# A change to a kernel

A Trainium2 kernel in raw Bass. Each change is traced through the code before it is run; then its result is given, and at the end why.

## The inputs

From the reference program:

~~~python
D_MODEL = 1024
BATCH = 1
SEQ = 256
DEPTH = 2
DEC_BATCH = 8
DEC_SEQ = 4
PAST_LEN = 1024
PAGE_SIZE = 128
N_EVEN = (DEPTH + 1) // 2
N_ODD = DEPTH // 2
HD_A = 64
D_A = D_MODEL // 2
H_A = D_A // HD_A
MOBA_BLOCK = 256
MOBA_TOPK = 3
Q_CHUNK = 16
N_BUCKETS = 32
MAX_DISTANCE = 128
C_CONV = D_MODEL // 2
CONV_W = 31
D_IN_EVEN = 3 * D_A + 2 * C_CONV
D_MIX_EVEN = D_A + C_CONV
D_GM = D_MODEL
GM_CHUNK = 128
G_C = 8
CG = D_GM // G_C
N_MEM = 256
H_X = 4
HD_X = D_MODEL // H_X
N_EXPERTS = 16
N_GROUPS = 4
EPG = N_EXPERTS // N_GROUPS
TOP_K = 2
D_FF = 512
ALPHA = (2 * DEPTH) ** 0.25
BETA = (8 * DEPTH) ** -0.25
LN_EPS = 1e-5
kernel_name = 'hybrid_moba_conv_gmlp_moe_decoder_step'
~~~

The reference program's inputs, by name, type and shape:

~~~text
x_prompt: float32 [1, 256, 1024]
x_sample: float32 [8, 4, 1024]
cache_k: float32 [1, 80, 128, 8, 64]
cache_v: float32 [1, 80, 128, 8, 64]
state_conv: float32 [1, 8, 30, 512]
cache_mem_k: float32 [2, 8, 256, 4, 256]
cache_mem_v: float32 [2, 8, 256, 4, 256]
page_table: int32 [8, 8]
mem_prompt: float32 [1, 256, 1024]
rel_bias: float32 [32, 8]
w_in_even: float32 [1, 1024, 2560]
conv_w: float32 [1, 31, 512]
conv_b: float32 [1, 512]
conv_ln_g: float32 [1, 512]
conv_ln_b: float32 [1, 512]
w_out_even: float32 [1, 1024, 1024]
w_in_odd: float32 [1, 1024, 2048]
sgu_ln_g: float32 [1, 1024]
sgu_ln_b: float32 [1, 1024]
sgu_w: float32 [1, 8, 128, 128]
sgu_b: float32 [1, 8, 128]
w_out_odd: float32 [1, 1024, 1024]
w_xq: float32 [2, 1024, 1024]
w_xkv: float32 [2, 1024, 2048]
w_xo: float32 [2, 1024, 1024]
w_router: float32 [1024, 16]
router_bias: float32 [16]
w_exp_gate: float32 [2, 16, 1024, 512]
w_exp_up: float32 [2, 16, 1024, 512]
w_exp_down: float32 [2, 16, 512, 1024]
ln_g: float32 [2, 3, 1024]
ln_b: float32 [2, 3, 1024]
~~~

## The kernel

This version passes the check below. Parts that the changes do not touch are left out, as marked.

~~~python
from contextlib import ExitStack
import numpy as np
import concourse.bass as bass
from concourse import mybir
ALU = mybir.AluOpType
ACT = mybir.ActivationFunctionType
X = mybir.AxisListType.X
F32 = mybir.dt.float32
I32 = mybir.dt.int32
BF16 = mybir.dt.bfloat16
P = 128
D = 1024
SEQ = 256
DB, DS = 8, 4
NTOK = SEQ + DB * DS
S0 = SEQ
DEPTH = 2
PAST, PAGE = 1024, 128
NPAGE = PAST // PAGE
# ... lines 20 to 22 left out
NB_BUCKET, MAXDIST = 32, 128
NMEM, HX, HDX = 256, 4, 256
NE, NG, EPG, DFF = 16, 4, 4, 512
FT = D // P
ALPHA = (2 * DEPTH) ** 0.25
# ... lines 28 to 30 left out
SLOTS = 6
KSTEPS, XSTEPS = 16, 8
PROMPT_SCORES_AFTER, PROMPT_VALUES_AFTER, MEMORY_VALUES_AFTER = 1, 10, 5
# ... lines 34 to 45 stand in the diff
def bucket(n):
    n = np.maximum(n, 0)
    half = NB_BUCKET // 2
# ... lines 49 to 52 left out
def shape_constants():
    c = np.zeros((P, NCONST), np.float32)
    c[:, C_ID:C_ID + P] = np.eye(P)
    row = np.arange(P)
# ... lines 57 to 68 left out
    c[32:, C_ONCE + 32:C_ONCE + 48] = 0
    c[:, C_LIMIT:C_LIMIT + NFURTHER] = CAP * np.arange(1, NFURTHER + 1) + 0.5
    c[:, C_PLACE:C_PLACE + NE] = CAP * np.arange(NE)
# ... lines 72 to 77 stand in the diff
        t[32 * j + bucket(n)[n >= 0], T_OH4 + np.arange(380)[n >= 0]] = 1
        k = np.arange(PAST)
# ... lines 80 to 84 left out
def unit_order():
# ... lines 86 to 89 left out
    for l in range(DEPTH):
# ... lines 91 to 96 left out
        u += [("memK", l, g, h) for g in range(2) for h in range(2)]
        u += [("memV", l, g, t) for g in range(2) for t in range(2)]
# ... lines 99 to 105 stand in the diff
def tile_order():
    t = []
    def add(stage, n, owners):
        t.extend((stage, i, owners[i % len(owners)]) for i in range(n))
# ... lines 110 to 150 left out
    for l in range(DEPTH):
# ... lines 152 to 190 left out
        if l + 1 < DEPTH:
            t.append((f"mk{l + 1}", 0, "s"))
        add(f"router{l}", 1, "s")
        add(f"xtok{l}", 6, "s")
# ... lines 195 to 201 stand in the diff
    return t
# ... lines 203 to 205 left out
def build(nc, x_prompt, x_sample, cache_k, cache_v, state_conv, cache_mem_k, cache_mem_v, page_table,
# ... lines 207 to 212 left out
    UIDX = {u: i for i, u in enumerate(units)}
# ... lines 214 to 222 left out
    with ExitStack() as ctx:
        def sb(name, shape, dt=F32):
            return ctx.enter_context(nc.sbuf_tensor(name, shape, dt))
# ... lines 226 to 235 stand in the diff
        parT = sb("parT", [P, FT, 14])
        cparT = sb("cparT", [P, 4, 34])
        wrt = sb("wrt", [P, FT, NE])
# ... lines 239 to 244 left out
        psS = ctx.enter_context(nc.psum_tensor("psS", [P, 2, 512], F32))
        psN = ctx.enter_context(nc.psum_tensor("psN", [P, 512], F32))
        psV = ctx.enter_context(nc.psum_tensor("psV", [P, 512], F32))
        def view(off, *shape):
            n = int(np.prod(shape))
            v = arena[:, off:off + n]
            if len(shape) == 2:
                return v.rearrange("p (a b) -> p a b", b=shape[1])
# ... lines 253 to 260 stand in the diff
        prow = view(1536, 1024)
# ... lines 262 to 267 left out
        xtok = view(7168, 3, 1024)
# ... lines 269 to 273 left out
        kT = view(12472, 4, NTOK)
        vtok = view(13624, 3, 512)
# ... lines 276 to 282 stand in the diff
        tab16 = rs[:, 0:190].bitcast(BF16)
# ... lines 284 to 295 left out
        XPT = view(10240, 2, 512)
# ... lines 297 to 306 stand in the diff
        PICK = view(11664, 3, NE)
        MORE = view(11712, NE)
        BASE = view(11728, NE)
        SCAN = view(11744, NE)
        ROW = view(11760, 2, 3)
        WT = view(11766, 2, 3)
        IDX = arena[:, 11772:11778].bitcast(I32).rearrange("p (a b) -> p a b", b=3)
# ... lines 314 to 316 left out
        STEPI, LASTI = arena[:, 11812:11844].bitcast(I32), arena[:, 11844:11845].bitcast(I32)
        STATS = view(11848, 3, 2, 6)
        MV = view(11884, 3, 2)
        VE, SD, RS, NM = (view(11890 + 3 * i, 3) for i in range(4))
        ones = view(11904, P)
# ... lines 322 to 332 stand in the diff
        vT = view(0, 8, NTOK)
# ... lines 334 to 338 left out
        rows_of = [P, P, DB * DS]
        def dram(name, *shape):
            return nc.dram_tensor(name, shape, F32, kind="Internal").ap()
        by_slot = dram("by_slot", NROW, D)
        unit_in = [sem(f"unit_in{i}") for i in range(SLOTS)]
        values_used = sem("values_used")
        acc_full = sem("acc_full")
# ... lines 346 to 363 left out
        scores_read = sem("scores_read")
# ... lines 365 to 383 left out
        mem_in = [sem(f"mem_in{l}") for l in range(DEPTH)]
        qx_ready = sem("qx_ready")
# ... lines 386 to 401 stand in the diff
        norm_ready = sem("token_norm_ready")
# ... lines 403 to 406 left out
        y_left = sem("y_left")
# ... lines 408 to 413 stand in the diff
                self.h = sem(f"{tag}_h")
                self.turned = sem(f"{tag}_h_turned")
                self.ht = sem(f"{tag}_ht")
                self.down = sem(f"{tag}_down")
# ... lines 418 to 425 stand in the diff
        out_even = sem("out_even")
        out_mem = sem("out_mem")
        out_rest = sem("out_rest")
# ... lines 429 to 431 left out
        def slot_rows(c):
            return bass.ds(nc.s_assert_within(CAP * c, 0, NROW - CAP,
                                              skip_runtime_bounds_check_because="there are at most NCHUNK chunks"), CAP)
        def ACC(stage, i):
            return acc[:, TIDX[stage, i] % NACC, :]
        def full(eng, stage, i):
            eng.wait_ge(acc_full, FILLED[TIDX[stage, i] + 1])
# ... lines 439 to 441 left out
        def bank_free(pe, stage, i):
            n = TIDX[stage, i] - NACC
            while n >= 0 and OWNER[n] == "-":
                n -= NACC
            if n >= 0:
                pe.wait_ge(*emptied_by(n))
        def evacuated(eng, stage, i):
            eng.wait_ge(*emptied_by(TIDX[stage, i]))
# ... lines 450 to 452 left out
        def owned(who, stage, n):
# ... lines 454 to 466 stand in the diff
            return 8 * turn_of(nth)
# ... lines 468 to 484 left out
        def slot_free(sp, u):
            if u < SLOTS:
# ... lines 487 to 493 stand in the diff
                full(sp, *READER[k])
        block = ctx.enter_context(nc.Block())
        @block.sync
        def _(sp):
            sp.dma_start(xtok[:, 0:2, :], x_prompt[0].rearrange("(t p) d -> p t d", p=P)).then_inc(in_x, 16)
            sp.dma_start(xtok[0:32, 2, :], x_sample.rearrange("b s d -> (b s) d")).then_inc(in_x, 16)
            sp.dma_start(pages[:, :], page_table.rearrange("(a b) n -> a (b n)", a=1)).then_inc(in_pages, 16)
            def mat(w, n):
                return w[:, 512 * n:512 * n + 512].rearrange("(k p) n -> p k n", p=P)
            def load(u, dst8):
                kind = units[u]
                s = unit_in[u % SLOTS]
                if kind[0] in "KV":
                    cache = cache_k if kind[0] == "K" else cache_v
                    _, g, c = kind
                    for b4 in range(4):
                        for t in range(2):
                            at = (4 * g + b4) * NPAGE + 2 * c + t
                            page = sp.value_load(pages[0:1, at:at + 1], min_val=0, max_val=NPHYS - 1)
                            sp.dma_start(dst8[:, 2 * b4 + t, :],
                                         cache[0, bass.ds(page, 1)].rearrange("a t h d -> (a t) (h d)")).then_inc(s, 16)
                    return
                if kind[0] == "memK":
                    _, l, g, h = kind
                    d4 = slot(u).rearrange("p (b t n) -> p b t n", b=4, t=2)
                    for b4 in range(4):
                        rows = cache_mem_k[l, 4 * g + b4].rearrange("(t p) h d -> p t (h d)", p=P)
                        sp.dma_start(d4[:, b4], rows[:, :, 512 * h:512 * h + 512]).then_inc(s, 16)
                    return
                if kind[0] == "memV":
                    _, l, g, t = kind
                    d4 = slot(u).rearrange("p (b n) -> p b n", b=4)
                    for b4 in range(4):
                        rows = cache_mem_v[l, 4 * g + b4].rearrange("(t p) h d -> p t (h d)", p=P)
                        sp.dma_start(d4[:, b4], rows[:, t, :]).then_inc(s, 16)
# ... lines 529 to 533 left out
                else:
                    _, l, n = kind
                    src = mat({"out": (w_out_even, w_out_odd)[l][0], "xkv": w_xkv[l], "xq": w_xq[l],
                               "xo": w_xo[l]}[kind[0]], n)
                sp.dma_start(dst8, src).then_inc(s, 16)
            u = 0
            while u < len(units):
                if units[u] == ("K", 0, 0):
                    sp.wait_ge(in_pages, 16)
                if u == UIDX["V", 0, 0] + SLOTS:
                    sp.wait_ge(kt_read, KSTEPS)
                    sp.dma_start(memtok[0], mem_prompt[0].rearrange("(t p) d -> p t d", p=P)).then_inc(mem_in[0], 16)
                if units[u][0] != "moe":
                    slot_free(sp, u)
                    load(u, slot(u).rearrange("p (k n) -> p k n", k=8))
# ... lines 549 to 578 stand in the diff
                return pe.matmul(out, lhsT, rhs, start=first, stop=last)
            def project(stage, u, rhs, j0, ready=None, cols=NTOK, order=tuple(range(8))):
                W = slot(u).rearrange("p (k n) -> p k n", k=8)
                arrived(pe, u)
                for j in range(4):
# ... lines 584 to 589 left out
                    last.then_inc(acc_full, 1)
            def mean_tile(stage, zz, w1, n, ready):
# ... lines 592 to 595 left out
                last.then_inc(acc_full, 1)
            pe.wait_ge(in_const, 16)
            pe.wait_ge(in_x, 32)
            for i in range(8):
# ... lines 600 to 603 left out
                last.then_inc(acc_full, 1)
# ... lines 605 to 609 left out
            W = slot(2).rearrange("p (k n) -> p k n", k=8)
# ... lines 611 to 806 left out
            def cross(l):
# ... lines 808 to 905 left out
                for i in range(4):
# ... lines 907 to 912 left out
                    last.then_inc(acc_full, 1)
                if l + 1 < DEPTH:
                    memory_turned(l + 1)
# ... lines 916 to 941 stand in the diff
                bank_free(pe, f"router{l}", 0)
                for t, r in enumerate(rows_of):
# ... lines 944 to 948 left out
                last.then_inc(acc_full, 1)
                for i in range(6):
                    t, half = i // 2, i % 2
# ... lines 952 to 955 left out
                    last.then_inc(acc_full, 1)
# ... lines 957 to 960 left out
                for t in (3, 0, 1, 2):
                    for s_ in range(min(t + 1, 3)):
                        last = mm(R[:, NE * t:NE * t + NE], cst[:, C_BEFORE:C_BEFORE + P] if s_ == t else ones,
                                  MASK[:, s_, :], s_ == 0, s_ == min(t, 2))
# ... lines 965 to 1020 stand in the diff
                        bank_free(pe, f"xf{l}", f)
                        for t, r in enumerate(rows_of):
# ... lines 1023 to 1025 left out
                        last.then_inc(acc_full, 1)
            for l in range(DEPTH):
                if l:
# ... lines 1029 to 1033 left out
                    mean_tile("vvar", mixT, ones_d[:, :], 8, lambda k: pe.wait_ge(sq_v, k // 2 + 1))
                    pe.wait_ge(w_masked, 1)
                    for i in range(2):
# ... lines 1037 to 1039 left out
                        last.then_inc(acc_full, 1)
# ... lines 1041 to 1045 left out
                    last.then_inc(acc_full, 1)
                    for i in range(6):
                        t, half = i // 2, i % 2
# ... lines 1049 to 1080 left out
        def evac(eng, who, stage, n, body):
            for i in owned(who, stage, n):
                full(eng, stage, i)
                body(i, ACC(stage, i)).then_inc(emptied[who], 1)
# ... lines 1085 to 1092 left out
        def common(eng, who):
            copy, scale = copier(eng, who), scaler(eng, who)
            def rows(i):
                return P if i < 2 else 32
            def xkt(l, i):
                for n in (4 * i + 1, 4 * i + 3):
                    if OWNER[TIDX[f"xkt{l}", n]] != who:
# ... lines 1100 to 1106 stand in the diff
            def kt(i, between=lambda n: None):
                for n in (4 * i + 1, 4 * i + 3):
                    full(eng, "kt", n)
                    if i >= 2:
                        eng.wait_ge(kt_read, i - 1)
                    copy(KT[:, i % 2, n % 4 - 1:n % 4 + 1, :], two_banks("kt", n)).then_inc(emptied[who], 1)
                    between(n)
            def cnew_left(l):
                eng.wait_ge(out_rest, 16 * (5, 6)[l])
            return dict(
# ... lines 1117 to 1130 left out
                mk=lambda l: evac(eng, who, f"mk{l}", 4, lambda i, a: copy(
# ... lines 1132 to 1135 left out
                mktok=lambda l: cnew_left(l) or evac(eng, who, f"mktok{l}", 4, lambda i, a: copy(
                    mktok[l][:, i // 2, 512 * (i % 2):512 * (i % 2) + 512], a)),
                xq=lambda l: evac(eng, who, f"xq{l}", 8, lambda i, a: scale(qT[:, i, :], a[:, 0:NTOK], HDX ** -0.5)),
# ... lines 1139 to 1147 stand in the diff
        def sample_rows(eng, who, g):
            copy = copier(eng, who)
            full(eng, f"pvt{g}", 0)
# ... lines 1151 to 1157 left out
            ins.then_inc(emptied[who], 1)
        def ptpo(eng, who, table, l=None):
            copy = copier(eng, who)
# ... lines 1161 to 1180 left out
        def _(dve):
            steps = [0]
            def link(ins):
                steps[0] += 1
                ins.then_inc(dve_step, 1)
                dve.wait_ge(dve_step, steps[0])
# ... lines 1187 to 1338 left out
            for l in range(DEPTH):
# ... lines 1340 to 1401 left out
                def mem_rows(g):
                    dve.wait_ge(values_used, 8 + 4 * l + 2 * g + 2)
                    dve.tensor_copy(XPV[:, 1, :], psN[:, :]).then_inc(xpv_ready, 1)
# ... lines 1405 to 1424 left out
                if l + 1 < DEPTH:
                    cm["memT"](l + 1)
# ... lines 1427 to 1432 stand in the diff
                sc, sel, cmp_ = RT[:, 48:96], RT[:, 96:144], RT[:, 144:336]
# ... lines 1434 to 1473 left out
                dve.tensor_tensor(POS, R[:, 0:48].rearrange("p (t e) -> p t e", t=3),
                                  BASE.unsqueeze(1).to_broadcast([P, 3, NE]), ALU.add).then_inc(emptied["v"], 1)
                evacuated(dve, f"rank{l}", 0)
                link(dve.tensor_tensor(POS, POS, MASK, ALU.mult))
# ... lines 1478 to 1492 stand in the diff
                link(dve.reciprocal(mx, mx))
                link(dve.tensor_tensor(COMB, tmp.rearrange("p (t e) -> p t e", t=3),
                                       mx.unsqueeze(2).to_broadcast([P, 3, NE]), ALU.mult))
                for pick in range(2):
# ... lines 1497 to 1528 stand in the diff
                    dve.wait_ge(gathered[t], 32 * (l + 1))
                    link(dve.scalar_tensor_tensor(out=YA[0:r, t, :], in0=YA[0:r, t, :], scalar=WT[0:r, 0, t:t + 1],
                                                  in1=XTOK[0:r, t, :], op0=ALU.mult, op1=ALU.add))
# ... lines 1532 to 1563 left out
        def _(act):
# ... lines 1565 to 1657 left out
            for l in range(DEPTH):
# ... lines 1659 to 1697 left out
                def mem_rows(g):
                    act.wait_ge(values_used, 8 + 4 * l + 2 * g + 2)
                    act.activation(XPV[:, 0, :], psV[:, :], ACT.Copy).then_inc(xpv_ready, 1)
# ... lines 1701 to 1717 left out
                    .then_inc(emptied["s"], 1)
# ... lines 1719 to 1742 stand in the diff
                    act.wait_ge(var_ready, 3 * l + t + 1)
# ... lines 1744 to 1751 left out
                if l + 1 < DEPTH:
                    evac(act, "s", f"xf{l}", 8, lambda f, a: act.activation(
                        xT[:, f, :], a[:, 0:NTOK], ACT.Identity, bias=parT[:, f, 3 * l + 8:3 * l + 9],
                        scale=parT[:, f, 3 * l + 2:3 * l + 3]))
        @block.gpsimd
        def _(pool):
# ... lines 1758 to 1767 left out
            pool.dma_start(rbias[:, :], router_bias.rearrange("(a e) -> a e", a=1).to_broadcast([P, NE])).then_inc(in_misc, 16)
# ... lines 1769 to 1787 left out
            pool.dma_start(new_conv_prompt[0, 0], cnew[0:30, 0, :]).then_inc(out_rest, 16)
            pool.dma_start(new_conv_sample[0, :, 26:30, :], cnew[0:32, 1, :]).then_inc(out_rest, 16)
# ... lines 1790 to 1806 left out
            for l in range(DEPTH):
                if l:
                    evacuated(pool, "vtok", 4), evacuated(pool, "vtok", 5)
# ... lines 1810 to 1848 stand in the diff
                    for pick, to in ((0, YA), (1, YB)):
                        pool.indirect_dma_start(to[0:r, t, :], None, by_slot,
                                                bass.IndirectOffsetOnAxis(IDX[0:r, pick, t:t + 1], 0)).then_inc(gathered[t], 16)
                if l == 0:
# ... lines 1853 to 1860 left out
                    pool.tensor_copy(W4R, W4.unsqueeze(2).to_broadcast([DS, 8, DB, DS])).then_inc(w_masked, 1)
# ... lines 1862 to 1872 left out
            pool.dma_start(y_prompt[0].rearrange("(t p) d -> p t d", p=P), YA[:, 0:2, :]).then_inc(out_rest, 16)
            pool.dma_start(y_sample.rearrange("b s d -> (b s) d"), YA[0:32, 2, :]).then_inc(out_rest, 16)
# ... lines 1875 to 1884 left out
def kernel(**inputs):
# ... lines 1886 to 1892 left out
    for name in _INS + list(consts):
        a = _np.ascontiguousarray(inputs[name] if name in inputs else consts[name])
        arrays[f"in_{name}"] = a
        args.append(nc.dram_tensor(f"in_{name}", a.shape, _mybir.dt.from_np(a.dtype), kind="ExternalInput").ap())
    for i, shape in enumerate(_OUTS):
        args.append(nc.dram_tensor(f"out_{i}", shape, _mybir.dt.float32, kind="ExternalOutput").ap())
# ... lines 1899 to 1901 left out
~~~

## The check

Each version is built for the chip and then run in the instruction-level simulator with its race detector on. The run must end, and the outputs must be finite and agree with the reference within bounds. A version can fail by a data race, a semaphore race, a deadlock, NaN or inf, wrong values, a read of memory that it has not written, or a refusal by the build. The simulator fills memory that was never written with NaN and refuses most reads of bytes that still belong to an earlier tile.

## Change 1, to the kernel above

~~~diff
--- before.py
+++ after.py
@@ -34,12 +34,12 @@
 UNIT = 8 * 512
 NACC = 4
 C_ID, C_OWN, C_IDX, C_FIRST, C_TRI = 0, 128, 192, 196, 200
-C_BEFORE, C_ONCE, C_LIMIT, C_PLACE, C_BLOCK, C_REP = 216, 344, 392, 400, 416, 448
-NCONST = 480
+C_BEFORE, C_ONCE, C_LIMIT, C_PLACE, C_BLOCK, C_REP, C_ROW = 216, 344, 392, 400, 416, 448, 480
+NCONST = 512
 CAP = 32
 NCHUNK = NE + (2 * NTOK - NE) // CAP
 NROW = CAP * NCHUNK
-NXT = -(-NROW // P)
+SETS = 3
 NFURTHER = -(-NTOK // CAP) - 1
 T_OH4, T_OHS = 0, 380
 NTABLE = 380 + PAST + DB * DS
@@ -72,6 +72,7 @@
     r = np.arange(32)
     c[:32, C_BLOCK:C_BLOCK + 32] = (r[:, None] // 4 == r[None, :] // 4) & (r[:, None] <= r[None, :])
     c[:4, C_REP:C_REP + 32] = np.tile(np.eye(4), 8)
+    c[:, C_ROW:C_ROW + CAP] = np.arange(CAP)
     t = np.zeros((P, NTABLE), np.float32)
     for j in range(4):
         n = np.arange(380) - 252 + 128 - j
@@ -99,7 +100,7 @@
         u += [("xo", l, n) for n in range(2)]
         if l + 1 < DEPTH:
             u += [("xkv", l + 1, n) for n in range(2)]
-        u += [("moe", l, n) for n in range(3 * NE)]
+        u += [("moe", l, n) for n in range(SLOTS)]
         if l + 1 < DEPTH:
             u += [("xkv", l + 1, n) for n in range(2, 4)]
     return u
@@ -195,7 +196,6 @@
         add(f"rank{l}", 1, "v")
         if l + 1 < DEPTH:
             t += [(f"mk{l + 1}", n, "s") for n in (1, 2, 3)]
-        add(f"xg{l}", 2 * NXT, "vs")
         if l + 1 < DEPTH:
             add(f"mv{l + 1}", 4, "s")
             add(f"xf{l}", 8, "vs")
@@ -226,10 +226,8 @@
         def sem(name):
             return ctx.enter_context(nc.semaphore(name))
         ring = sb("ring", [P, SLOTS, UNIT])
-        xT = sb("xT", [P, FT, NTOK])
-        zT = sb("zT", [P, FT, NTOK])
-        mixT = sb("mixT", [P, FT, NTOK])
-        qT = sb("qT", [P, FT, NTOK])
+        feats = sb("feats", [P, 4 * FT * NTOK])
+        xT, zT, mixT, qT = (feats[:, FT * NTOK * i:FT * NTOK * (i + 1)].rearrange("p (f m) -> p f m", f=FT) for i in range(4))
         arena = sb("arena", [P, 17408])
         cst = sb("cst", [P, NCONST])
         ones_d = sb("ones_d", [P, P])
@@ -253,8 +251,6 @@
             if len(shape) == 3:
                 return v.rearrange("p (a b c) -> p a b c", b=shape[1], c=shape[2])
             return v
-        def flat(t, a, b):
-            return t.rearrange("p f m -> p (f m)")[:, 0:a * b].rearrange("p (a b) -> p a b", b=b)
         ident = cst[:, C_ID:C_ID + P]
         KT = view(0, 8, 512).rearrange("p (s b) m -> p s b m", s=2)
         tab = view(0, NTABLE)
@@ -276,7 +272,6 @@
         SBIAS = view(15160, 1024)
         OBIAS = view(16184, 2, 32)
         PTP = view(16248, 2, 384)
-        NOUGHT = SBIAS
         RB4 = view(17016, 32)
         SBL = view(17048, 128)
         ucmp = std[:, 0:128].rearrange("p (f m) -> p f m", f=4)
@@ -297,10 +292,9 @@
         QX = [arena[:, a:a + 2048].rearrange("p (b f m) -> p b f m", f=8, m=32) for a in (11264, 4096)]
         MKT = [[view(13312, 4, 512), view(15360, 4, 512)], [view(2048, 4, 512), view(15104, 4, 512)]]
         memtok = [view(2048, 2, 1024), view(8448, 2, 1024)]
-        XE = view(0, FT, NROW)
+        EXTRA = [arena[:, 0:UNIT], arena[:, UNIT:2 * UNIT], feats[:, 2 * FT * NTOK:2 * FT * NTOK + UNIT]]
         YA, YB = view(0, 3, 1024), view(3072, 3, 1024)
         XTOK = view(8448, 3, 1024)
-        XROWS = [flat(b, 2, 1024) for b in (zT, mixT, qT)]
         POS = view(11520, 3, NE)
         COMB = view(11568, 3, NE)
         MASK = view(11616, 3, NE)
@@ -322,11 +316,14 @@
         OVER = view(12032, NE, NFURTHER)
         RT = arena[:, 12128:12128 + 672]
         work = zT.rearrange("p f m -> p (f m)")
-        XS = work[:, 0:256].rearrange("p (f m) -> p f m", m=CAP)
-        SG = work[:, 256:512]
-        H = work[:, 512:768]
-        HT = work[:, 768:896].rearrange("p (j m) -> p j m", j=2)
-        YS = work[0:CAP, 896:1920]
+        XS = work[:, 0:256].rearrange("p (j m) -> p j m", j=2)
+        XR = work[:, 256:512]
+        SG = work[:, 512:768]
+        H = work[:, 768:1024]
+        HT = work[:, 1024:1152].rearrange("p (j m) -> p j m", j=2)
+        YS = work[:, 1152:1664]
+        PT, EQA, EQB = (work[:, 1664 + 96 * i:1760 + 96 * i].rearrange("p (t m) -> p t m", m=CAP) for i in range(3))
+        LEFT = work[:, 1952:1958].rearrange("p (a b) -> p a b", b=3)
         W4 = arena[0:DS, 10496:10528].rearrange("p (g t) -> p g t", g=8)
         W4R = arena[0:DS, 10528:10784].rearrange("p (g b t) -> p g b t", g=8, b=DB)
         GAMMA, BETA = view(12800, 1024), view(13824, 1024)
@@ -386,16 +383,11 @@
         comb_ready = sem("comb_ready")
         ranks_ready = sem("ranks_ready")
         scores_set = sem("router_scores_set")
-        slots_ready = sem("slots_ready")
-        scattered = sem("scattered")
-        nought = sem("nought_set")
-        slots_zero = sem("slots_zero")
-        rows_in = [sem(f"rows_in{i}") for i in range(3)]
+        extra_in = [sem(f"extra_in{i}") for i in range(3)]
         ones_ready = sem("rank_ones_ready")
         steps_ready = sem("steps_ready")
         x_scaled = sem("x_scaled")
-        gate_up_used = sem("gate_up_used")
-        down_used = sem("down_used")
+        expert_used = sem("expert_used")
         gathered = [sem(f"gathered{t}") for t in range(3)]
         var_ready = sem("token_var_ready")
         sd_ready = sem("token_sd_ready")
@@ -408,6 +400,11 @@
         y_right = sem("y_right")
         class Chunks:
             def __init__(self, tag):
+                self.table = sem(f"{tag}_table")
+                self.compared = sem(f"{tag}_compared")
+                self.picked = sem(f"{tag}_picked")
+                self.rows_out = sem(f"{tag}_rows_out")
+                self.rows_turned = sem(f"{tag}_rows_turned")
                 self.rows = sem(f"{tag}_x_rows")
                 self.gate_up = sem(f"{tag}_gate_up")
                 self.silu = sem(f"{tag}_silu")
@@ -418,8 +415,6 @@
                 self.y = sem(f"{tag}_y")
                 self.stored = sem(f"{tag}_y_stored")
         chunks = [Chunks(f"chunk{l}") for l in range(DEPTH)]
-        def matrix_done(sp, j, n):
-            sp.wait_ge((gate_up_used, gate_up_used, down_used)[j], n)
         g_in = sem("gmlp_in")
         w_masked = sem("w_masked")
         mixed = sem("mixed")
@@ -454,13 +449,19 @@
             return [i for i in range(n) if OWNER[TIDX[stage, i]] == who]
         def slot(u):
             return ring[:, u % SLOTS, :]
-        LANDED = []
+        def experts_in(j):
+            return -(-(NE - j // 3) // SETS)
+        LANDED, BEFORE = [], []
         total = [0] * SLOTS
         for n, k in enumerate(units):
-            total[n % SLOTS] += 16 * (8 if k[0] in "KV" else 4 if k[0][:3] == "mem" else 1)
+            BEFORE.append(total[n % SLOTS])
+            total[n % SLOTS] += 16 * (8 if k[0] in "KV" else 4 if k[0][:3] == "mem" else experts_in(k[2]) if k[0] == "moe" else 1)
             LANDED.append(total[n % SLOTS])
-        def arrived(eng, u, more=0):
-            eng.wait_ge(unit_in[u % SLOTS], LANDED[u] + more)
+        def arrived(eng, u):
+            eng.wait_ge(unit_in[u % SLOTS], LANDED[u])
+        def place(l, p, j):
+            u = UIDX["moe", l, 3 * p + j] if p < 2 else None
+            return (slot(u), unit_in[u % SLOTS], BEFORE[u]) if p < 2 else (EXTRA[j], extra_in[j], 16 * experts_in(6) * l)
         def turn_of(nth):
             return 2 * (nth // 3) + nth % 3
         def xr(nth):
@@ -487,7 +488,8 @@
                 return
             k = units[u - SLOTS]
             if k[0] == "moe":
-                matrix_done(sp, k[2] % 3, NE * k[1] + k[2] // 3 + 1)
+                p = k[2] // 3
+                sp.wait_ge(expert_used, NE * k[1] + p + 1 + SETS * (experts_in(3 * p) - 1))
             elif k[0] in ("V", "memV"):
                 sp.wait_ge(values_used, 4 * k[1] + k[2] + 1 if k[0] == "V" else 8 + 4 * k[1] + 2 * k[2] + k[3] + 1)
             else:
@@ -549,30 +551,26 @@
                     u += 1
                     continue
                 l = units[u][1]
-                def expert_pair(i, first):
-                    for j in range(6):
-                        if first:
-                            slot_free(sp, u + j)
-                        else:
-                            matrix_done(sp, j % 3, NE * l + j // 3 - 1 + 2 * i)
-                        e = 2 * i + j // 3
-                        w = (w_exp_gate, w_exp_up, w_exp_down)[j % 3]
-                        k = 8 if j % 3 < 2 else 4
-                        sp.dma_start(slot(u + j).rearrange("p (k n) -> p k n", k=k),
-                                     w[l, bass.ds(e, 1)].rearrange("a (k p) n -> p (a k) n", p=P))\
-                          .then_inc(unit_in[(u + j) % SLOTS], 16)
-                expert_pair(0, True)
-                sp.wait_ge(scattered, 16 * 6 * (l + 1))
-                for n in range(3):
-                    sp.dma_start(XROWS[n], by_slot[256 * n:256 * n + 256].rearrange("(t p) d -> p t d", p=P))\
-                      .then_inc(rows_in[n], 16)
-                full(sp, f"xg{l}", 3)
-                sp.dma_start(XROWS[0], by_slot[768:1024].rearrange("(t p) d -> p t d", p=P)).then_inc(rows_in[0], 16)
-                full(sp, f"xg{l}", 5)
-                sp.dma_start(XROWS[1][0:NROW - 1024, 0, :], by_slot[1024:NROW]).then_inc(rows_in[1], 16)
-                with sp.Fori(1, NE // 2) as i:
-                    expert_pair(i, False)
-                u += 3 * NE
+                def expert(e, p, n):
+                    for j in range(3):
+                        where, landed, _ = place(l, p, j)
+                        w = (w_exp_gate, w_exp_up, w_exp_down)[j]
+                        sp.dma_start(where.rearrange("p (k n) -> p k n", k=(8, 8, 4)[j]),
+                                     w[l, bass.ds(e, 1)].rearrange("a (k p) n -> p (a k) n", p=P)).then_inc(landed, 16)
+                for p in range(2):
+                    for j in range(3):
+                        slot_free(sp, u + 3 * p + j)
+                    expert(p, p, 0)
+                full(sp, f"var{3 * l + 1}", 0)
+                sp.wait_ge(out_mem, 32 * (l + 1))
+                expert(2, 2, 0)
+                with sp.Fori(1, NE // SETS) as n:
+                    for p in range(SETS):
+                        sp.wait_ge(expert_used, NE * l + 1 + p + SETS * (n - 1))
+                        expert(SETS * n + p, p, n)
+                sp.wait_ge(expert_used, NE * l + NE - SETS)
+                expert(NE - 1, 0, NE // SETS)
+                u += SLOTS
         @block.tensor
         def _(pe):
             def mm(out, lhsT, rhs, first, last):
@@ -916,26 +914,37 @@
                 mean_tile(f"var{nth}", mixT, ones_d[:, :], 8, lambda k: pe.wait_ge(squared, 4 * turn_of(nth) + k // 2 + 1))
                 if l + 1 < DEPTH:
                     memory_keys(l + 1, (0,))
+            def pick(S, c):
+                pe.wait_ge(S.table, c + 1)
+                for t in range(3):
+                    for q in range(4):
+                        last = mm(psN[32 * q:32 * q + 32, 0:256], PT[:, t, :], XTOK[:, t, 256 * q:256 * q + 256], t == 0, t == 2)
+                last.then_inc(S.picked, 1)
+            def turn_picked(S, c):
+                pe.wait_ge(S.rows_out, c + 1)
+                for j in range(2):
+                    last = pe.transpose(psN[:, P * j:P * j + P], XR[:, P * j:P * j + P], ident)
+                last.then_inc(S.rows_turned, 1)
             def gate_and_up(S, c, Wg, Wu):
                 pe.wait_ge(S.rows, c + 1)
                 for k in range(8):
                     for q in range(4):
-                        last = mm(psS[32 * q:32 * q + 32, 0, 0:256], XS[:, k, :],
+                        last = mm(psS[32 * q:32 * q + 32, 0, 0:256], XS[:, k % 2, 32 * (k // 2):32 * (k // 2) + 32],
                                   (Wg, Wu)[q // 2][:, k, 256 * (q % 2):256 * (q % 2) + 256], k == 0, k == 7)
                 last.then_inc(S.gate_up, 1)
             def turn_h(S, c):
                 pe.wait_ge(S.h, c + 1)
+                pe.wait_ge(S.y, c + 1)
                 for j in range(2):
-                    last = pe.transpose(psN[:, P * j:P * j + P], H[:, P * j:P * j + P], ident)
+                    last = pe.transpose(psV[:, P * j:P * j + P], H[:, P * j:P * j + P], ident)
                 last.then_inc(S.turned, 1)
             def down(S, c, Wd):
-                pe.wait_ge(S.y, c + 1)
                 pe.wait_ge(S.ht, c + 1)
                 for k in range(4):
                     for q in range(4):
                         last = mm(psV[32 * q:32 * q + 32, 0:256], HT[:, k % 2, 32 * (k // 2):32 * (k // 2) + 32],
                                   Wd[:, k, 256 * q:256 * q + 256], k == 0, k == 3)
-                return last.then_inc(S.down, 1)
+                last.then_inc(S.down, 1)
             def mark(signal):
                 mm(acc[0:32, 3, 511:512], ident[:, 0:32], ident[:, 0:1], True, True).then_inc(signal, 1)
             def experts(l):
@@ -965,56 +974,35 @@
                 last.then_inc(acc_full, 1)
                 if l + 1 < DEPTH:
                     memory_keys(l + 1, (1, 2, 3))
-                for i in range(2 * NXT):
-                    t, half = i // 2, i % 2
-                    r = min(P, NROW - P * t)
-                    if half == 0 and t % 2 == 0:
-                        pe.wait_ge(rows_in[t // 2 % 3], 16 * (1 + t // 6 + (2 * l if t // 2 % 3 < 2 else l)))
-                    bank_free(pe, f"xg{l}", i)
-                    for f in range(4):
-                        at = 512 * half + P * f
-                        last = pe.transpose(ACC(f"xg{l}", i)[:, P * f:P * f + r], XROWS[t // 2 % 3][0:r, t % 2, at:at + P],
-                                            ident[0:r, 0:r])
-                    last.then_inc(acc_full, 1)
-                for i in range(2 * NXT):
-                    evacuated(pe, f"xg{l}", i)
+                S = chunks[l]
+                pick(S, 0)
+                turn_picked(S, 0)
+                def expert(e, p, n):
+                    W = []
+                    for j in range(3):
+                        where, landed, before = place(l, p, j)
+                        W.append(where.rearrange("p (k n) -> p k n", k=(8, 8, 4)[j]))
+                        pe.wait_ge(landed, before + 16 + 16 * n)
+                    extra = pe.value_load(STEPI[0:1, bass.ds(2 * e, 1)], min_val=0, max_val=NFURTHER)
+                    first = pe.value_load(STEPI[0:1, bass.ds(2 * e + 1, 1)], min_val=0, max_val=NCHUNK - 1)
+                    with pe.Fori(0, extra + 1) as j:
+                        c = first + j
+                        gate_and_up(S, c, W[0], W[1])
+                        pick(S, c + 1)
+                        turn_h(S, c)
+                        turn_picked(S, c + 1)
+                        down(S, c, W[2])
+                    mark(expert_used)
                 pe.wait_ge(steps_ready, l + 1)
-                S = chunks[l]
-                u0 = UIDX["moe", l, 0]
-                def matrices(e):
-                    return [slot(u0 + 3 * (e % 2) + j).rearrange("p (k n) -> p k n", k=(8, 8, 4)[j]) for j in range(3)]
-                def expert_in(e, j, pairs_on):
-                    arrived(pe, u0 + 3 * (e % 2) + j, 16 * pairs_on)
-                def expert(e, n, i, into):
-                    Wg, Wu, Wd = matrices(e)
-                    extra = pe.value_load(STEPI[0:1, bass.ds(2 * n, 1)], min_val=0, max_val=NFURTHER)
-                    first = pe.value_load(STEPI[0:1, bass.ds(2 * n + 1, 1)], min_val=0, max_val=NCHUNK - 1)
-                    expert_in(e, 2, i)
-                    with pe.If(extra > 0):
-                        with pe.Fori(0, extra) as j:
-                            c = first + j
-                            gate_and_up(S, c + 1, Wg, Wu)
-                            down(S, c, Wd)
-                            turn_h(S, c + 1)
-                    c = first + extra
-                    mark(gate_up_used)
-                    if into is not None:
-                        Ng, Nu, _ = matrices(e + 1)
-                        expert_in(e + 1, 0, into), expert_in(e + 1, 1, into)
-                        gate_and_up(S, c + 1, Ng, Nu)
-                    down(S, c, Wd)
-                    mark(down_used)
-                    if into is not None:
-                        turn_h(S, c + 1)
-                Wg, Wu, _ = matrices(0)
-                expert_in(0, 0, 0), expert_in(0, 1, 0)
-                gate_and_up(S, 0, Wg, Wu)
-                turn_h(S, 0)
-                with pe.Fori(0, NE // 2 - 1) as i:
-                    expert(0, 2 * i, i, i)
-                    expert(1, 2 * i + 1, i, i + 1)
-                expert(0, NE - 2, NE // 2 - 1, NE // 2 - 1)
-                expert(1, NE - 1, NE // 2 - 1, None)
+                for i in range(3 if l + 1 < DEPTH else 0):
+                    evacuated(pe, f"mk{l + 1}", i + 1)
+                for i in range(6):
+                    evacuated(pe, f"xtok{l}", i)
+                evacuated(pe, f"rank{l}", 0)
+                with pe.Fori(0, NE // SETS) as n:
+                    for p in range(SETS):
+                        expert(SETS * n + p, p, n)
+                expert(NE - 1, 0, NE // SETS)
                 if l + 1 < DEPTH:
                     memory_values(l + 1)
                     for f in range(8):
@@ -1100,7 +1088,8 @@
                         continue
                     full(eng, f"xkt{l}", n)
                     if l == 0 and i == 0:
-                        eng.wait_ge(slots_zero, 16 * NXT)
+                        eng.wait_ge(scores_read, 2)
+                        eng.wait_ge(out_rest, 16 * 5)
                     if 8 * l + i >= 2:
                         eng.wait_ge(xk_read, 8 * l + max(i - 1, 0))
                     copy(MKT[l][i % 2][:, n % 4 - 1:n % 4 + 1, :], two_banks(f"xkt{l}", n)).then_inc(emptied[who], 1)
@@ -1139,9 +1128,6 @@
                 xkt=xkt,
                 xtok=lambda l: evac(eng, who, f"xtok{l}", 6, lambda i, a: copy(
                     XTOK[0:rows_of[i // 2], i // 2, 512 * (i % 2):512 * (i % 2) + 512], a[0:rows_of[i // 2], :])),
-                xg=lambda l: evac(eng, who, f"xg{l}", 2 * NXT, lambda i, a: copy(
-                    XE[:, 4 * (i % 2):4 * (i % 2) + 4, P * (i // 2):min(P * (i // 2) + P, NROW)],
-                    a.rearrange("p (f m) -> p f m", f=4)[:, :, 0:min(P, NROW - P * (i // 2))])),
                 vtok=lambda: evac(eng, who, "vtok", 6, lambda i, a: copy(
                     gvtok[0:rows(i // 2), i // 2, 512 * (i % 2):512 * (i % 2) + 512], a[0:rows(i // 2), :])),
             )
@@ -1427,6 +1413,8 @@
                 normalise(3 * l + 1)
                 dve.memset(RT[:, 48:96], 1.0).then_inc(scores_set, 1)
                 dve.memset(ones, 1.0).then_inc(ones_ready, 1)
+                dve.memset(XTOK[32:64, 2, :], 0.0)
+                dve.memset(XTOK[64:128, 2, :], 0.0)
                 dve.memset(MV, 0.0).then_inc(chunks[l].y, 1)
                 evacuated(dve, f"router{l}", 0)
                 dve.wait_ge(in_misc, 16)
@@ -1478,15 +1466,27 @@
                 dve.tensor_reduce(ROW[:, 0, :], POS, X, ALU.max)
                 link(dve.tensor_reduce(ROW[:, 1, :], POS, X, ALU.add))
                 link(dve.tensor_tensor(ROW[:, 1, :], ROW[:, 1, :], ROW[:, 0, :], ALU.subtract))
-                dve.tensor_copy(IDX, ROW).then_inc(slots_ready, 1)
+                S = chunks[l]
+                row = cst[:, C_ROW:C_ROW + CAP].unsqueeze(1).to_broadcast([P, 3, CAP])
+                def table(c):
+                    dve.wait_ge(S.table, c)
+                    compare(c)
+                def compare(c):
+                    dve.tensor_tensor(EQA, LEFT[:, 0, :].unsqueeze(2).to_broadcast([P, 3, CAP]), row, ALU.is_equal)
+                    dve.tensor_tensor(EQB, LEFT[:, 1, :].unsqueeze(2).to_broadcast([P, 3, CAP]), row, ALU.is_equal)                       .then_inc(S.compared, 1)
+                    dve.wait_ge(S.compared, c + 1)
+                    dve.tensor_tensor(PT, EQA, EQB, ALU.add)
+                    dve.tensor_scalar(LEFT, LEFT, -float(CAP), None, ALU.add).then_inc(S.table, 1)
+                link(dve.tensor_copy(LEFT, ROW))
+                compare(0)
                 link(dve.tensor_copy(STEPS.rearrange("p (e j) -> p e j", j=2)[:, :, 0], MORE))
                 link(dve.tensor_scalar(STEPS.rearrange("p (e j) -> p e j", j=2)[:, :, 1], BASE, 1.0 / CAP, None, ALU.mult))
                 link(dve.tensor_tensor(LASTF, MORE[:, NE - 1:NE], STEPS[:, 2 * NE - 1:2 * NE], ALU.add))
+                dve.tensor_copy(IDX, ROW)
                 dve.tensor_copy(STEPI, STEPS)
                 dve.tensor_copy(LASTI, LASTF).then_inc(steps_ready, 1)
-                dve.wait_ge(out_mem, 32 * (l + 1))
-                cm["xg"](l)
-                full(dve, f"xg{l}", 2 * NXT - 1)
+                dve.wait_ge(S.picked, 1)
+                table(1)
                 dve.memset(H[0:64, :], 0.0)
                 link(dve.tensor_tensor(tmp, sc, top, ALU.mult))
                 link(dve.tensor_reduce(mx, tmp.rearrange("p (t e) -> p t e", t=3), X, ALU.add))
@@ -1497,32 +1497,24 @@
                     link(dve.tensor_tensor(PICK, POS, ROW[:, pick, :].unsqueeze(2).to_broadcast([P, 3, NE]), ALU.is_equal))
                     link(dve.tensor_tensor(PICK, PICK, COMB, ALU.mult))
                     link(dve.tensor_reduce(WT[:, pick, :], PICK, X, ALU.add))
-                S = chunks[l]
-                def hidden(c):
+                def chunk(c):
                     dve.wait_ge(S.silu, c + 1)
                     dve.tensor_tensor(H[64:128, :], SG[64:128, :], psS[64:128, 0, 0:256], ALU.mult).then_inc(S.h, 1)
-                def hidden_turned(c):
                     dve.wait_ge(S.turned, c + 1)
-                    dve.tensor_copy(HT, psN[:, 0:256].rearrange("p (j m) -> p j m", j=2)[:, :, 64:128]).then_inc(S.ht, 1)
-                def rows_out(c):
+                    dve.tensor_copy(HT, psV[:, 0:256].rearrange("p (j m) -> p j m", j=2)[:, :, 64:128]).then_inc(S.ht, 1)
+                    table(c + 2)
+                def rows_left(c, to):
                     dve.wait_ge(S.down, c + 1)
-                    for q in range(4):
-                        last = dve.tensor_copy(YS[:, 256 * q:256 * q + 256], psV[32 * q:32 * q + 32, 0:256])
-                    last.then_inc(S.y, 1)
+                    dve.tensor_copy(to, psV[:, 0:256]).then_inc(S.y, 1)
                 dve.wait_ge(steps_ready, l + 1)
                 last = dve.value_load(LASTI[0:1, 0:1], min_val=NE - 1, max_val=NCHUNK - 1)
-                hidden(0)
-                hidden_turned(0)
-                hidden(1)
-                rows_out(0)
-                hidden_turned(1)
-                with dve.Fori(1, last) as c:
-                    hidden(c + 1)
-                    dve.wait_ge(S.stored, 16 * c)
-                    rows_out(c)
-                    hidden_turned(c + 1)
-                dve.wait_ge(S.stored, 16 * last)
-                rows_out(last)
+                for c in range(2):
+                    chunk(c)
+                    rows_left(c, YS[:, 256 * c:256 * c + 256])
+                with dve.Fori(2, last + 1) as c:
+                    chunk(c)
+                    dve.wait_ge(S.stored, 64 * (c - 1))
+                    rows_left(c, YS[:, bass.ds((c & 1) * 256, 256)])
                 dve.wait_ge(x_scaled, l + 1)
                 def z_rows(t):
                     r = rows_of[t]
@@ -1719,24 +1711,21 @@
                 cm["xtok"](l)
                 if l + 1 < DEPTH:
                     memory_keys(l + 1, (1, 2, 3))
-                act.wait_ge(out_mem, 32 * (l + 1))
-                cm["xg"](l)
                 S = chunks[l]
-                def take(c, at):
-                    act.activation(XS, XE[:, :, at], ACT.Copy).then_inc(S.rows, 1)
-                def silu(c):
+                def rows_in_order(c):
+                    act.wait_ge(S.picked, c + 1)
+                    act.activation(XR, psN[:, 0:256], ACT.Copy).then_inc(S.rows_out, 1)
+                    act.wait_ge(S.rows_turned, c + 1)
+                    act.activation(XS, psN[:, 0:256].rearrange("p (j m) -> p j m", j=2), ACT.Copy).then_inc(S.rows, 1)
+                rows_in_order(0)
+                act.wait_ge(steps_ready, l + 1)
+                last = act.value_load(LASTI[0:1, 0:1], min_val=NE - 1, max_val=NCHUNK - 1)
+                with act.Fori(0, last + 1) as c:
                     act.wait_ge(S.gate_up, c + 1)
                     act.activation(SG[64:128, :], psS[0:64, 0, 0:256], ACT.Silu).then_inc(S.silu, 1)
-                for i in range(2 * NXT):
-                    evacuated(act, f"xg{l}", i)
-                act.wait_ge(steps_ready, l + 1)
-                last = act.value_load(LASTI[0:1, 0:1], min_val=NE - 1, max_val=NCHUNK - 1)
-                take(0, slice(0, CAP))
-                silu(0)
-                with act.Fori(0, last) as c:
-                    take(c + 1, slot_rows(c + 1))
-                    act.wait_ge(S.h, c + 1)
-                    silu(c + 1)
+                    rows_in_order(c + 1)
+                act.activation(XTOK[:, 0:2, :], XTOK[:, 0:2, :], ACT.Copy, scale=ALPHA)
+                act.activation(XTOK[0:32, 2, :], XTOK[0:32, 2, :], ACT.Copy, scale=ALPHA).then_inc(x_scaled, 1)
                 if l + 1 < DEPTH:
                     memory_values(l + 1, (0, 1))
                 for t, r in enumerate(rows_of):
@@ -1810,39 +1799,28 @@
                     pool.dma_start(new_gmlp_v[0].rearrange("b s d -> (b s) d"), gvtok[0:32, 2, :]).then_inc(out_rest, 16)
                 if l == 0:
                     last_channels()
-                    pool.wait_ge(scores_read, 2)
-                    pool.memset(NOUGHT, 0.0).then_inc(nought, 1)
-                    pool.wait_ge(nought, 1)
-                    for n in range(NXT):
-                        r = min(P, NROW - P * n)
-                        pool.dma_start(by_slot[P * n:P * n + r], NOUGHT[0:r]).then_inc(slots_zero, 16)
                     full(pool, "xpo0", 3)
                     pool.dma_start(memtok[1], mem_prompt[0].rearrange("(t p) d -> p t d", p=P)).then_inc(mem_in[1], 16)
                 for i in range(4):
                     evacuated(pool, f"mv{l}", i), evacuated(pool, f"mktok{l}", i)
                 pool.dma_start(new_mem_v[l, 0].rearrange("(t p) h d -> p t (h d)", p=P), mvtok[l]).then_inc(out_mem, 16)
                 pool.dma_start(new_mem_k[l, 0].rearrange("(t p) h d -> p t (h d)", p=P), mktok[l]).then_inc(out_mem, 16)
-                for i in range(6):
-                    evacuated(pool, f"xtok{l}", i)
-                pool.wait_ge(slots_zero, 16 * NXT)
-                pool.wait_ge(slots_ready, l + 1)
-                for t, r in enumerate(rows_of):
-                    for pick in range(2):
-                        pool.indirect_dma_start(by_slot, bass.IndirectOffsetOnAxis(IDX[0:r, pick, t:t + 1], 0),
-                                                XTOK[0:r, t, :], None).then_inc(scattered, 16)
                 if l + 1 == DEPTH:
                     pool.dma_start(GAMMA, ln_g[l, 2:3].to_broadcast([P, D])).then_inc(ln_rows, 16)
                     pool.dma_start(BETA, ln_b[l, 2:3].to_broadcast([P, D])).then_inc(ln_rows, 16)
-                pool.wait_ge(scattered, 16 * 6 * (l + 1))
-                pool.tensor_scalar(XTOK[:, 0:2, :], XTOK[:, 0:2, :], ALPHA, None, ALU.mult)
-                pool.tensor_scalar(XTOK[0:32, 2, :], XTOK[0:32, 2, :], ALPHA, None, ALU.mult).then_inc(x_scaled, 1)
                 S = chunks[l]
                 pool.wait_ge(steps_ready, l + 1)
                 last = pool.value_load(LASTI[0:1, 0:1], min_val=NE - 1, max_val=NCHUNK - 1)
-                with pool.Fori(0, last + 1) as c:
+                def store(rows, at):
+                    for q in range(4):
+                        pool.dma_start(by_slot[rows, 256 * q:256 * q + 256], YS[32 * q:32 * q + 32, at]).then_inc(S.stored, 16)
+                pool.wait_ge(S.y, 2)
+                store(slice(0, CAP), slice(0, 256))
+                with pool.Fori(1, last + 1) as c:
                     pool.wait_ge(S.y, c + 2)
-                    pool.dma_start(by_slot[slot_rows(c)], YS).then_inc(S.stored, 16)
-                pool.wait_ge(S.stored, 16 * last + 16)
+                    pool.wait_ge(S.stored, 64 * c)
+                    store(slot_rows(c), bass.ds((c & 1) * 256, 256))
+                pool.wait_ge(S.stored, 64 * last + 64)
                 pool.tensor_tensor(SPARE, LASTF[0:1], LASTF[0:1], ALU.add).then_inc(all_stored, 1)
                 pool.wait_ge(all_stored, l + 1)
                 for t, r in enumerate(rows_of):
~~~

### Trace

1. The diff in order.
   - Constants: adds C_ROW (480..511), NCONST 512, SETS=3; NXT goes; "moe" units drop from 48 to 6 per layer; the xg tiles go.
   - feats replaces four tensors. EXTRA covers arena 0:8192 and feats 4608:8704 (all of mixT, part of qT). The views in zT are laid out anew.
   - Semaphores: extra_in, expert_used, and table, compared, picked, rows_out, rows_turned per layer replace scattered, slots_zero, rows_in and others.
   - experts_in, BEFORE, place and slot_free; the loading loop on SP.
   - PE: pick and turn_picked in psN, turn_h moved to psV, a loop over experts.
   - xkt waits; DVE one-hot table PT, YS with two halves; ACT rows_in_order; Pool stores by quarters, with no scatter and no zero fill.

2. Unit counts. 48 and 6 are both multiples of SLOTS, so later slots keep their numbers. experts_in gives 6, 5, 5 for p = 0, 1, 2 (experts 0,3..15; 1,4..13; 2,5..14), 16 in all. `pe.wait_ge(landed, before + 16 + 16 * n)` asks 16 at n=0 and 96 at n=5 for p=0, which matches six loads. EXTRA starts layer 1 at 16*5=80, which matches.

3. SP reuse. At n=1, p=0 the wait is expert_used 16l+1, which is expert 0 done. At n=4, p=2 it is 16l+12, expert 11. The last load waits 16l+13, expert 12, the last user of set 0. slot_free afterwards asks 1+15=16 for p=0 and 2+12=14 for p=1. Each landed semaphore has one DMA in flight, so no wait can be met by a later load's partial counts, the hazard the Trainium skill's DMA page warns of.

4. Are the EXTRA bytes free? SP waits `full(sp, f"var{3 * l + 1}", 0)` and out_mem. The var tile being full means PE has read mixT. The left-out body of normalise could read mixT after that; the printed lines do not show it, and the left-out placement of the transposed memory had already to survive XE and XROWS, which covered nearly the same bytes. No fault is shown here.

5. Table on DVE. compare(0) follows the link of LEFT. table(c) waits S.table >= c, which the subtraction in compare(c-1) sets, so LEFT is right and EQA, EQB are free. PT reuse: table(1) waits S.picked 1; table(c+2) stands after S.turned c+1, and PE issues pick(c+1) before turn_h(c), in program order. PT is therefore read before it is rewritten. At c=last the table runs to last+2, one more than PE reads, harmless. Rows 32 to 127 of the third token tile are zeroed by the two memsets, so whatever one-hot those rows hold multiplies zero.

6. psN cycle. pick(0) fills four quadrants with K=128, each with its own start, so the per-quadrant zero region is respected. ACT copies to XR and raises rows_out; PE transposes into psN; ACT copies to XS and raises rows; gate_and_up(c) waits rows before pick(c+1) overwrites psN. XS is rewritten only after ACT has waited gate_up c+1. Closed.

7. psV cycle. turn_h(c) waits S.y c+1; the MV memset gives 1 and rows_left(c-1) gives c+1. The DVE copy to HT raises ht, down waits it and overwrites psV, and rows_left waits down. SG and psS of chunk c+1 come only after down(c), which follows ht, which follows h. Closed.

8. YS and the stores. rows_left(2) waits stored 64, the whole of chunk 0; Pool's store(c) waits 64c first, so one chunk is in flight. The final wait is 64*(last+1). `YS[32 * q:32 * q + 32, at]` to columns 256q matches the quadrant layout of down. by_slot rows of every used chunk are written before the gather.

9. xkt. slots_zero used to follow Pool's scores_read wait; `eng.wait_ge(scores_read, 2)` restores it, and `out_rest, 16 * 5` equals the count cnew_left(0) uses. Closed.

10. pick(0): who orders the read of XTOK? Its moving operand is `XTOK[:, t, 256 * q:256 * q + 256]`, written by ACT in `cm["xtok"](l)`, six tiles, owner "s". The only wait in pick is `pe.wait_ge(S.table, c + 1)`, raised by DVE. Before the change Pool stood behind `evacuated(pool, f"xtok{l}", i)` for all six; that loop is removed.
    PE's own `evacuated(pe, f"xtok{l}", i)` comes after `pick(S, 0)` and `turn_picked(S, 0)`, too late for it.

11. Does a bank wait cover it? In layer 0 the tiles run xtok 0..5 at k..k+5, rank k+6, mk1 n=1..3 at k+7..k+9. With NACC=4 the mk tiles reuse the banks of xtok 3, 4, 5, so, provided the left-out body of memory_keys calls bank_free, PE has waited for all six before pick(0). Layer 0 is closed on that footing.

12. Layer 1 has no mk tiles: `if l + 1 < DEPTH` drops them both in tile_order and on PE. The last tile before pick is rank at k+6, whose bank_free can name k+2, xtok 2. xtok 3 (second half of token tile 1) and xtok 4, 5 (token tile 2, rows 0 to 31) have no wait in front of pick.

13. Does DVE carry the order instead? S.table follows `evacuated(dve, f"rank{l}", 0)`, which DVE itself raises, and the router tile, which ACT empties before its xtok copies. Neither names the later xtok copies. DVE lines 1434 to 1473 and PE lines 957 to 960 are left out and could hold another wait; the printed waits give none. ACT's copies of xtok 3..5 and PE's read of the same bytes are then on two engines with nothing between them. The engines run independently unless a semaphore joins them, as the Trainium skill's architecture page says.
    In time ACT is probably well ahead, since DVE works through the whole ranking first, so values may come out right; the detector judges order, not luck.

14. End of use: ACT scales XTOK after rows_in_order(last+1), which has waited picked last+2, so the final pick is covered. The YA and YB gathers over EXTRA follow all_stored, hence every down. Closed.

15. Weighing: counts, loops and buffer reuse hold. The one open access is pick(S, 0) of layer 1 reading XTOK before any wait on xtok 3 to 5. It involves no unwritten bytes on a likely schedule, so the forecast is a data race on XTOK between ACT's copies and PE's matmul. The remaining doubt lies in the left-out lines.

Verdict before the run: it fails with a data race (chance of passing: 14 in 100).

### Result

The version failed with a data race.

~~~text
RaceCondition: Single-core race (core 0)
READ(arena) without proper synchronization with prior op WRITE(arena) which is Activation instruction #388, but this READ is only synchronized with Activation instructions through #387.
Prior Instruction I-8965 : ACT Activation wait:S[acc_full]>=391 out=[dt.float32@arena_set+9984:[[17408, 128], [1, 512]]] in=[dt.float32@acc_set:[[2048, 128], [1, 512]], 0, 1, 0] func=ActivationFunctionType.Copy  update:S[emptied_by_act]++1
Current Instruction I-6247 :  PE Matmult out=[dt.float32@psN_set+32768:[[512, 32], [1, 256]]] in=[dt.float32@arena_set+9984:[[17408, 128], [1, 256]], dt.float32@feats_set+4000:[[9216, 128], [1, 32]]] start_tensor_calc=False stop_tensor_calc=False tile_size=(128, 32) tile_position=(0, 64) 
~~~

## Trying a fix

Steps 10 and 12: arena 9984 is 8448+1536, the second half of XTOK token tile 1, xtok 3, written by Activation #388; PE is covered only through #387. PE must wait before `pick(S, 0)`. The removed Pool waits also stood before the loads of GAMMA and BETA; they return there.

~~~diff
--- before.py
+++ after.py
@@ -975,4 +975,6 @@
                 if l + 1 < DEPTH:
                     memory_keys(l + 1, (1, 2, 3))
+                for i in range(6):
+                    evacuated(pe, f"xtok{l}", i)
                 S = chunks[l]
                 pick(S, 0)
@@ -997,6 +999,4 @@
                 for i in range(3 if l + 1 < DEPTH else 0):
                     evacuated(pe, f"mk{l + 1}", i + 1)
-                for i in range(6):
-                    evacuated(pe, f"xtok{l}", i)
                 evacuated(pe, f"rank{l}", 0)
                 with pe.Fori(0, NE // SETS) as n:
@@ -1806,9 +1806,11 @@
                 pool.dma_start(new_mem_v[l, 0].rearrange("(t p) h d -> p t (h d)", p=P), mvtok[l]).then_inc(out_mem, 16)
                 pool.dma_start(new_mem_k[l, 0].rearrange("(t p) h d -> p t (h d)", p=P), mktok[l]).then_inc(out_mem, 16)
+                S = chunks[l]
+                pool.wait_ge(steps_ready, l + 1)
                 if l + 1 == DEPTH:
+                    for i in range(6):
+                        evacuated(pool, f"xtok{l}", i)
                     pool.dma_start(GAMMA, ln_g[l, 2:3].to_broadcast([P, D])).then_inc(ln_rows, 16)
                     pool.dma_start(BETA, ln_b[l, 2:3].to_broadcast([P, D])).then_inc(ln_rows, 16)
-                S = chunks[l]
-                pool.wait_ge(steps_ready, l + 1)
                 last = pool.value_load(LASTI[0:1, 0:1], min_val=NE - 1, max_val=NCHUNK - 1)
                 def store(rows, at):
~~~

All six ACT copies now precede the first pick, and later picks inherit that order. ACT empties the xtok tiles before waiting on S.picked, so no cycle appears. Pool loads GAMMA and BETA only after the ranking and those copies, and DVE raises steps_ready without needing Pool. No count changes. The remaining risk is a second race hidden behind this one, most likely over the EXTRA bytes or in a left-out line. Chance of passing: 77 in 100.

The patched version passed the check.

The patched version passed the simulator's check; it was not run on a chip. The moved loop cures the fault, since PE now waits for the `xtok` copies before `pick(S, 0)`. The Pool hunk is not proven: no run tested it alone, and no message named GAMMA or BETA. The removed waits stood before these loads, but the printed lines do not show whether they guarded any earlier access to their bytes, so that part of the try rests on left-out lines. The hunk also puts both loads behind `steps_ready`, an order for which no run shows a need.

## Why change 1 failed

A semaphore wait orders only what stands after it, so an engine's read of a buffer that another engine writes must stand after a wait that orders it behind those writes, directly or through a chain of other waits. The Trainium skill's architecture page says that engines run in parallel and synchronise only through semaphores, so the hazard is real on a chip; whether stale bytes would be read depends on timing. Before the change, Pool waited for all six tiles before it read XTOK.

The trace in hindsight. Step 12 decided it, with step 10, which had already found the misplaced waits; both hold.

Steps 4, 11 and 13 leaned on left-out lines: the body of normalise, `bank_free` inside `memory_keys`, and the DVE and PE lines around the ranking. The result settles step 13's doubt for the reported read: no hidden wait orders it after that copy. It leaves tiles 4 and 5 unreported. The patched version passed with the waits before step 4's EXTRA loads unchanged, so the check found no race on those buffers. No run showed a second fault.

To carry over. When an edit gives an engine a new read of a buffer that another engine writes, check for every producer tile that a wait before that read covers it, directly or through a chain, and do so layer by layer: a bank-reuse wait that covers the tile in one layer may be absent in another.
